# A change to a kernel

A Trainium2 kernel in raw Bass. Each change is traced through the code before it is run; then its result is given, and at the end why.

## The inputs

From the reference program:

~~~python
D_MODEL = 1024
BATCH = 1
SEQ = 256
DEPTH = 4
N_MIXERS = 3
HEAD_DIM = 64
RMS_EPS = 1e-6
NSA_HEADS = 16
NSA_GROUPS = 4
NSA_REP = NSA_HEADS // NSA_GROUPS
NSA_KV = NSA_GROUPS * HEAD_DIM
CMP_BLOCK = 32
CMP_STRIDE = 16
CMP_HIDDEN = 256
SLC_BLOCK = 64
SLC_TOPK = 16
WINDOW = 512
WIN_QBLOCK = 128
NSA_Q_CHUNK = 64
NSA_IN = NSA_HEADS * HEAD_DIM + 6 * NSA_KV + 3 * NSA_HEADS
NSA_SPLITS = [NSA_HEADS * HEAD_DIM + i * NSA_KV for i in range(7)]
MOBA_HEADS = 16
MOBA_BLOCK = 256
MOBA_TOPK = 3
MOBA_Q_CHUNK = 32
CONV_WIDTH = 3
D_FF = -(-8 * D_MODEL // (3 * 256)) * 256
DEPTH_2 = 2
GRID_W = 64
CTX_LEN = 256
Q_BLOCK = 128
ROPE_THETA = 10000.0
LN_EPS = 1e-5
D_FF_2 = 4 * D_MODEL
MLA_HEADS = 8
MLA_Q_RANK = 512
MLA_KV_RANK = 256
MLA_NOPE = 128
MLA_ROPE = 64
MLA_V = 128
NA_HEADS = 16
NA_HEAD_DIM = D_MODEL // NA_HEADS
NA_WIN_ROWS = 8
NA_WIN_COLS = 16
GQA_HEAD_DIM = 128
GQA_Q_HEADS = D_MODEL // GQA_HEAD_DIM
GQA_KV_HEADS = GQA_Q_HEADS // 4
def setup_inputs(seed=0):
    out = dict(first_inputs(seed))
    for name, value in second_inputs(seed + 1).items():
        if name != "x":
            out[name + "_2"] = value
    return out
def setup_inputs(seed=0):
    import zlib
    import numpy as np
    out = dict(_drawn_inputs(seed))
    spreads = {}
    factors = {'norm_final': 3.011,
     'nsa_cmp_pos_k': 6.396,
     'mla_q_norm_2': 8.0,
     'mla_kv_norm_2': 8.0,
     'na_b_qkv_2': 8.0,
     'na_rpb_2': 8.0}
    for name, (base, spread) in spreads.items():
        noise = np.random.default_rng([zlib.crc32(name.encode()), seed]).standard_normal(out[name].shape)
        drawn = base * np.exp(spread * noise) if base else spread * noise
        out[name] = __import__('jax').numpy.asarray(drawn.astype(out[name].dtype))
    for name, factor in factors.items():
        out[name] = (out[name] * factor).astype(out[name].dtype)
    return out
~~~

## The kernel

This version passes the check below. Parts that the changes do not touch are left out, as marked.

~~~python
from contextlib import ExitStack
import concourse.bass as bass
from concourse import mybir
from concourse.alu_op_type import AluOpType as ALU
import numpy as np
ACT = mybir.ActivationFunctionType
F32 = mybir.dt.float32
F32R = mybir.dt.float32r
AX_X = mybir.AxisListType.X
P = 128
D = 1024
S = 256
KD = D // P
# ... lines 14 to 20 left out
FT = D_FF // P
MLA_H, NOPE, ROPE, MLA_V, Q_RANK, KV_RANK = 8, 128, 64, 128, 512, 256
QR, KR = Q_RANK // P, KV_RANK // P
# ... lines 24 to 27 left out
ALPHA = float(np.float32((2.0 * 2) ** 0.25))
NEG = -1e30
ADA_CHUNKS = 6
MOD_TILES = 2 * ADA_CHUNKS * KD
LAT = slice(S, 2 * S)
CTX = slice(0, S)
ALL = slice(0, 2 * S)
TILES = 16
UC = TILES * P
HALF_FT = FT // 2
SMALL_UNIT = 2 * P + 2 * HD + KD * 3 * HEADS
PROGRAM = [("nsa", 0), ("ffn", 0), ("moba", 0), ("ffn", 1), ("conv", 0), ("ffn", 2), ("nsa", 1), ("ffn", 3),
           ("enter", 0), ("mla", 0), ("mlp", 0), ("na", 0), ("mlp", 1)]
WIDTHS = {
# ... lines 42 to 52 left out
SLOTS = 3
LAZY = 3
ADA_GATE = [j for j in range(LAZY + 1, FT) if j % 3 != 0]
ADA_DOWN = range(3)
ADA_EARLY = 4 * (len(ADA_GATE) + len(ADA_DOWN))
ADA_MLP = [1, 1, 1, 1, 2, 2, 2, 2] * 3 + [0] * 8
def _stream():
    units = [(stage, arg, j) for stage, arg in PROGRAM for j in range(len(WIDTHS[stage]))]
    stream, ada = [("weights", n) for n in range(SLOTS)], 0
# ... lines 62 to 87 left out
    SMALL[_name] = slice(_at, _at + _width)
    _at += _width
# ... lines 90 to 96 stand in the diff
def halves(width):
    cut = -(-width // (2 * P)) * P
    return slice(0, cut), slice(cut, width)
def program(nc, weights, small, x_t, c_rows, ctx_t, na_bias, na_bv, out_t):
    with ExitStack() as ctx:
        def sem(name):
            return ctx.enter_context(nc.semaphore(name))
        def sb(name, shape, dt=F32):
            return ctx.enter_context(nc.sbuf_tensor(name, shape, dt))
# ... lines 106 to 109 left out
        X = sb("X", [P, KD, 2 * S])
        a_hi = sb("a_hi", [P, KD, 2 * S], F32R)
        a_lo = sb("a_lo", [P, KD, 2 * S], F32R)
# ... lines 113 to 119 left out
        v_sb = sb("v_sb", [P, 4, D])
        pe_sb = sb("pe_sb", [P, 5, 2 * S])
        p_ring = sb("p_ring", [P, 3, 2 * S])
        t_ring = sb("t_ring", [P, 2, 2 * S])
        sm = sb("sm", [P, N_SMALL])
        mod = sb("mod", [P, MOD_TILES, 2])
# ... lines 126 to 129 left out
        recip = sb("recip", [P, 4, 4])
        mod_g, mod_b = sb("mod_g", [P, KD, 2]), sb("mod_b", [P, KD, 2])
        alpha_g, alpha_b = sb("alpha_g", [P, KD]), sb("alpha_b", [P, KD])
        spare = sb("spare", [P, 1])
# ... lines 134 to 139 stand in the diff
        sq_sum = p_ring[:, 0, 0:S]
        rstd = p_ring[:, 2, :]
# ... lines 142 to 148 stand in the diff
        CMP_BANK = (7, 4)
        CMP_SUM = (5, 6)
        MEAN, TOK, SPREAD = 4, 5, 6
        def col(name, i=0, n=1):
            return sm[:, SMALL[name].start + i:SMALL[name].start + i + n]
        ident, ones = col("ident", 0, P), col("ones", 0, P)
        small_loaded, x_loaded = sem("small_loaded"), sem("x_loaded")
        landed = [sem(f"landed{i}") for i in range(SLOTS)]
# ... lines 157 to 166 stand in the diff
                                          "recip", "spread")}
        recip_ready, spread_done = sem("recip_ready"), sem("spread_done")
        centered, x_norm = sem("centered"), sem("x_norm")
        normed, norm_hi, operand = sem("normed"), sem("norm_hi"), sem("operand")
# ... lines 171 to 173 left out
        att = {n: {e: sem(f"{n}_{e}") for e in ("s_ready", "s_taken", "exp_done", "p_ready", "t_ready",
                                                "t_taken", "pv_done", "o_hi", "o_ready")}
               for n in ("nsa0", "nsa1", "moba0", "mla0", "na0")}
        nsa = [{e: sem(f"{e}{j}") for e in ("shifted", "blocks", "blocks_hi", "blocks_ready", "gelu", "gelu_t", "gelu_ready", "cmp_scores",
# ... lines 178 to 184 stand in the diff
            if n > 0:
                eng.wait_ge(s, n)
        def raw(u, c):
            return w_raw[:, u % SLOTS, c]
        def unit(cnt, rings):
            u, made = cnt.next("unit"), []
            for j, ring in enumerate(rings):
                p = cnt.next(ring)
                last = j == len(rings) - 1
                made.append((BANK[ring] + p % 2, p,
                             (unit_done, u + 1) if last else (mid_ready, cnt.next("mid") + 1)))
            return u, made
        def half(e):
            return slice(HD * e, HD * e + HD)
        def causal_pair(tile, q_tile, k_tile, v_of, first, last, gate_at=None, cmp=None):
# ... lines 200 to 265 left out
        PAIR_SLOTS = 3
# ... lines 267 to 289 left out
        c_act = [X[:, KD // 2 * j:KD // 2 * (j + 1), CTX] for j in range(2)]
        ada_w = pe_sb[:, 1:5, :].rearrange("p (s a) n -> p s (a n)", s=2)
# ... lines 292 to 299 stand in the diff
        HALVES = [(CTX, 1), (LAT, 0)]
        conv_z, conv_out = (v_sb[:, 2 * h:2 * h + 2, :].rearrange("p a (b t) -> p (a b) t", b=4) for h in range(2))
        norm_slot = [p_ring[:, 2, S * h:S * h + S] for h in range(2)]
        def mods(layer, chunk, k, s):
            j = (layer * ADA_CHUNKS + chunk) * KD + k
            return mod[:, j, s:s + 1]
# ... lines 306 to 330 left out
        def _(pe):
            cnt = Counts()
            n = dict(sq=0, tile=0, hid=0, ln=0, res=0, recip=0, unit=None, fresh=None)
            def mm(out, stationary, moving, start, stop):
                return nc.tensor.matmul(out, stationary, moving, start=start, stop=stop)
            def begin(u):
                wait(pe, lo_split, 2 * u + 1)
                n["unit"] = u
# ... lines 339 to 343 left out
            def fm_tile(out, slot, tile, x, start, stop):
                c = slice(tile * P, tile * P + P)
                weights_at(c)
                xh, xl = x
                mm(out, w_hi[:, slot, c], xh, start, False)
                mm(out, w_hi[:, slot, c], xl, False, False)
                return mm(out, w_lo[:, slot, c], xh, False, stop)
# ... lines 351 to 368 left out
            def start_product(ring, p):
                wait(pe, taken[ring], p - 1)
            def fm_unit(rings, xs, tile_at=None, each=False, between=None):
                u, made = start_unit(rings)
                T = xs[0][0].shape[-1]
# ... lines 374 to 391 left out
            def tm_unit(xs_of, halves, width, ncols):
                u, made = start_unit("D" * len(halves))
                for (bank, p, (ready, _)), (tt, c0) in zip(made, halves):
                    start_product("D", p)
                    tm(ps[:, bank, 0:ncols], u % SLOTS, lambda k: slice(k * width + c0, k * width + c0 + ncols),
# ... lines 397 to 407 stand in the diff
                for j in range(S // P):
                    last = mm(ps[:, STAT, j:j + 1], sq_sum[:, j * P:(j + 1) * P], ones[:, 0:1], True, True)
                last.then_inc(sum_done, 1)
            def residual_spread():
                n["recip"] += 1
                pe.wait_ge(recip_ready, n["recip"])
                for j in range(S // P):
                    last = mm(ps[:, STAT, j * P:(j + 1) * P], stat[:, j:j + 1].to_broadcast([P, P]), ident, True, True)
                last.then_inc(spread_done, 1)
# ... lines 417 to 421 left out
            def operands(nk=KD):
                n["fresh"] = n["tile"]
                n["tile"] += nk
            def operand_at(k):
                if n["fresh"] is not None:
                    pe.wait_ge(operand, n["fresh"] + k + 1)
# ... lines 428 to 434 stand in the diff
                    fm_unit(rings, xs)
            def out_units(src, tile_ready, between=None, begun=0):
                for i in range(begun, 4):
                    fm_unit("DD", src, None if i else lambda k: pe.wait_ge(tile_ready, k + 1), i == 0,
                            between if i == 1 else None)
# ... lines 440 to 487 left out
                            last = nc.tensor.matmul(ps[rows, o, q], v, moving, start=it["first"] and j == 0,
                                                    stop=j == len(it["pv"]) - 1, skip_group_check=True)
                        last.then_inc(a["pv_done"], 1)
            def pair_attention(name, src, beside):
                a, items = att[name], ITEMS[name]
                N, W = len(items), WIDTH[name]
# ... lines 494 to 503 left out
                            last = fm_tile(ps[:, bank, 0:S], out["unit"] % SLOTS, j * KD + k, src[k], k == 0, k == KD - 1)
# ... lines 505 to 543 left out
                                last = nc.tensor.matmul(ps[half(e), o, q], v, moving, start=it["first"] and j == 0,
                                                        stop=j == many - 1, skip_group_check=True)
# ... lines 546 to 655 left out
            def run_ffn(i):
# ... lines 657 to 664 left out
                def down():
# ... lines 666 to 669 left out
                    for h, u in enumerate((u0, u1)):
                        if h == 1:
                            begin(u1)
                            pe.wait_ge(hid_ready, n["hid"])
                        xs = [(hid_hi[:, f * S:(f + 1) * S], hid_lo[:, f * S:(f + 1) * S])
                              for f in range(h * HALF_FT, (h + 1) * HALF_FT)]
# ... lines 676 to 700 stand in the diff
                fm_unit("A" * 8, ckv)
# ... lines 702 to 744 left out
            for stage_name, arg in PROGRAM:
                run[stage_name](arg)
# ... lines 747 to 753 stand in the diff
            def split(u):
                wait(act, landed[u % SLOTS], 16 * (u // SLOTS + 1))
                for c in halves(UNIT_WIDTHS[u]):
                    nc.scalar.copy(w_hi[:, u % SLOTS, c], raw(u, c)).then_inc(hi_split, 1)
            def ahead(u):
                if u + 2 < U:
                    split(u + 2)
            def next_unit(rings):
                return unit(cnt, rings)
            def drain(dst, made, rows=slice(0, P), func=None, **kw):
                bank, p, (ready, count) = made
                wait(act, ready, count)
                src = ps[rows, bank, 0:dst.free_size()]
# ... lines 767 to 791 stand in the diff
                    n["tile"] += 1
                    nc.scalar.activation(a_hi[:, k, CTX], X[:, k, LAT], ACT.Copy, scale=gain[:, k:k + 1]).then_inc(norm_hi, 1)
                wait(act, res_acc, r - 1)
                nc.scalar.activation(t_ring[:, r % 2, 0:S], X[:, k, LAT], ACT.Square).then_inc(res_sq, 1)
            def residual_tile(made, k, gain, ring="D"):
# ... lines 797 to 801 left out
            def residual_deviation():
                n["sum"] += 1
                act.wait_ge(sum_done, n["sum"])
                nc.scalar.activation(stat[:, 0:S // P], ps[:, STAT, 0:S // P], ACT.Sqrt, bias=col("rms_eps"), scale=1.0 / D
                                     ).then_inc(std_ready, 1)
# ... lines 807 to 907 left out
            def skip(rings, times=1):
                for _ in range(times):
                    u, _ = next_unit(rings)
                    ahead(u)
# ... lines 912 to 981 left out
            def run_conv(_):
# ... lines 983 to 989 left out
                mixer_ends(col("norm_ffn", 2 * KD, KD))
# ... lines 991 to 996 stand in the diff
                    gated = p_ring[:, made[0][1] % 2, 0:S]
                    if j < LAZY:
                        act.wait_ge(taken["A"], made[0][1] + 1)
# ... lines 1000 to 1011 left out
                d0 = cnt.n["D"]
                def down():
# ... lines 1014 to 1062 stand in the diff
            def run_mlp(i):
                cols, T = (ALL, 2 * S) if i == 0 else (LAT, S)
# ... lines 1065 to 1108 left out
            for stage_name, arg in PROGRAM:
                run[stage_name](arg)
# ... lines 1111 to 1117 stand in the diff
                n["step"] += 1
            def sync():
                dve.wait_ge(dve_step, n["step"])
            def minus(out, a, b):
                return v.tensor_tensor(out, a, b.bitcast(F32), ALU.subtract)
            def split(u):
                for j, c in enumerate(halves(UNIT_WIDTHS[u])):
                    wait(dve, hi_split, 2 * u + j + 1)
                    minus(w_lo[:, u % SLOTS, c], raw(u, c), w_hi[:, u % SLOTS, c]).then_inc(lo_split, 1)
            def ahead(u):
                if u + 2 < U:
                    split(u + 2)
            def next_unit(rings):
                return unit(cnt, rings)
            def skip(rings, times=1):
                for _ in range(times):
                    u, _ = next_unit(rings)
                    ahead(u)
            def ready(made):
                bank, p, (s_, c) = made
                wait(dve, s_, c)
                return bank
            def ada_tile():
# ... lines 1141 to 1144 left out
                for s_ in range(2):
                    wait(dve, ada_sum, 2 * a + 4 + s_)
# ... lines 1147 to 1157 stand in the diff
                v.reciprocal(stat[:, :], stat[:, :]).then_inc(recip_ready, 1)
                n["spread"] += 1
                dve.wait_ge(spread_done, n["spread"])
            def norm_row():
                residual_deviation()
                step(v.tensor_copy(r_row[:, :], ps[:, STAT, 0:S]))
                sync()
# ... lines 1165 to 1171 left out
            def scaled(made, dst, ring="A"):
                bank = ready(made)
                return v.tensor_tensor(dst, ps[:, bank, 0:S], r_row[:, :], ALU.mult).then_inc(taken[ring], 1)
            def scaled_unit(dst):
                u, made = next_unit("AA")
# ... lines 1177 to 1206 stand in the diff
                    next_layer, chunk, op_cols, res_cols = then
                    j = (next_layer * ADA_CHUNKS + chunk) * KD
                    shift, scale = mod[:, j:j + KD, :], mod[:, j + KD:j + 2 * KD, :]
# ... lines 1210 to 1232 left out
                        v.tensor_tensor(squares, t_ring[:, 0, 0:T], t_ring[:, 1, 0:T], ALU.add).then_inc(ln["added"], 2)
                        return
                    dve.wait_ge(ln["added"], r0 + k)
                    v.tensor_tensor(squares, squares, t_ring[:, k % 2, 0:T], ALU.add).then_inc(ln["added"], 1)
# ... lines 1237 to 1311 left out
                dve.wait_ge(x_norm, n["norm"])
# ... lines 1313 to 1321 stand in the diff
                wait(dve, res_acc, r)
                v.tensor_tensor(sq_sum, sq_sum, t_ring[:, r % 2, 0:S], ALU.add).then_inc(res_acc, 1)
# ... lines 1324 to 1337 left out
            def pair_attention(name, beside=None, bias=False):
                a, items = att[name], ITEMS[name]
                N, W = len(items), WIDTH[name]
# ... lines 1341 to 1550 left out
            def run_conv(_):
# ... lines 1552 to 1558 left out
                    v.tensor_tensor(c, ps[:, ready(made[0]), 0:S], r_sq, ALU.mult).then_inc(taken["A"], 1)
                    bank = ready(made[1])
                    dve.wait_ge(taken["A"], made[0][1] + 1)
                    v.tensor_tensor(conv_z[:, k, :], ps[:, bank, 0:S], c, ALU.mult).then_inc(taken["D"], 1)
# ... lines 1563 to 1585 left out
                        v.tensor_tensor(y, ps[:, bank, 0:S], y, ALU.mult).then_inc(taken["D"], 1)
# ... lines 1587 to 1590 left out
                    ahead(u)
# ... lines 1592 to 1597 stand in the diff
                    t0 = n["tile"]
# ... lines 1599 to 1621 left out
                        v.tensor_tensor(y, y, gated, ALU.mult).then_inc(taken["D"], 1)
# ... lines 1623 to 1625 left out
                        v.tensor_tensor(y, ps[:, bank, 0:S], gated, ALU.mult).then_inc(taken["D"], 1)
# ... lines 1627 to 1640 left out
                def down(k):
# ... lines 1642 to 1646 left out
                    v.tensor_tensor(x, ps[:, bank, 0:S], x, ALU.add).then_inc(taken["D"], 1)
                    if k < KD - 1:
                        ahead(u1)
                    raw_low(k, gain)
# ... lines 1651 to 1678 stand in the diff
                v.tensor_tensor(turned, ps[:, bank, LAT], col("sin", 0, S), ALU.mult).then_inc(taken["D"], 1)
                step(v.tensor_tensor(dst[:, LAT], dst[:, LAT], col("cos", 0, S), ALU.mult))
                sync()
                dve.wait_ge(taken["D"], made[1] + 1)
# ... lines 1683 to 1714 stand in the diff
            def run_mlp(i):
                cols, T = (ALL, 2 * S) if i == 0 else (LAT, S)
# ... lines 1717 to 1753 left out
                            v.tensor_tensor(y_acc[:, k, 0:T], ps[:, bank, 0:T], y_acc[:, k, 0:T], ALU.add).then_inc(taken["D"], 1)
# ... lines 1755 to 1770 left out
            def run_na(_):
# ... lines 1772 to 1780 left out
                pair_attention("na0", lambda i: value_unit(3) if i == 0 else None, bias=True)
# ... lines 1782 to 1789 stand in the diff
    t = w.reshape(kt, P, m, mt, P).transpose(2, 1, 3, 0, 4)
# ... lines 1791 to 1799 left out
    for stage_name, j in PROGRAM:
# ... lines 1801 to 1903 left out
    bias = np.asarray(rpb)[:, dr, dc]
# ... lines 1905 to 1910 left out
    units, ada_units = _units(i), iter(_ada_units(i))
    weights = np.zeros((P, len(STREAM), UC), np.float32)
    for at, (kind, _) in enumerate(STREAM):
# ... lines 1914 to 1931 left out
~~~

## The check

Each version is built for the chip and then run in the instruction-level simulator with its race detector on. The run must end, and the outputs must be finite and agree with the reference within bounds. A version can fail by a data race, a semaphore race, a deadlock, NaN or inf, wrong values, a read of memory that it has not written, or a refusal by the build. The simulator fills memory that was never written with NaN and refuses most reads of bytes that still belong to an earlier tile.

## Change 1, to the kernel above

~~~diff
--- before.py
+++ after.py
@@ -90,7 +90,7 @@
 N_SMALL = _at
 class Counts:
     def __init__(self):
-        self.n = {"unit": 0, "ada": 0, "A": 0, "D": 0, "mid": 0, "hid": 0, "relu": 2, "res": 0}
+        self.n = {"unit": 0, "ada": 0, "A": 0, "D": 0, "E": 0, "mid": 0, "hid": 0, "relu": 2, "res": 0}
     def next(self, name):
         self.n[name] += 1
         return self.n[name] - 1
@@ -134,6 +134,7 @@
         stat = sb("stat", [P, S // P])
         r_row = sb("r_row", [P, S])
         ln_stat = sb("ln_stat", [P, 3, 4])
+        low_stat = sb("low_stat", [P, 2, 4])
         cmp_max = sb("cmp_max", [P, 2 * HEADS])
         cmp_sum = sb("cmp_sum", [P, 2 * HEADS])
         q_sb, k_sb = qk[:, 0:KD], qk[:, KD:2 * KD]
@@ -142,7 +143,7 @@
         ln_sum, ln_sq = p_ring[:, 2, :], p_ring[:, 1, :]
         y_acc = q_sb
         ps = ctx.enter_context(nc.psum_tensor("ps", [P, 8, 512], F32))
-        BANK = {"A": 0, "D": 2}
+        BANK = {"A": 0, "D": 2, "E": 4}
         products = ps[:, 5:7, :].rearrange("p a (b n) -> p (a b) n", n=S)
         STAT, S0, T0, O0 = 7, 0, 3, 5
         PAIR_S, PAIR_T, PAIR_O = ((0, 1), (6, 7)), (4, 5), (2, 3)
@@ -157,10 +158,9 @@
         hi_split, lo_split = sem("hi_split"), sem("lo_split")
         unit_done = sem("unit_done")
         mid_ready = sem("mid_ready")
-        taken = {r: sem(f"taken_{r}") for r in "AD"}
+        taken = {r: sem(f"taken_{r}") for r in "ADE"}
         c_loaded, c_late_loaded, ada_landed = sem("c_loaded"), sem("c_late_loaded"), [sem("ada_landed0"), sem("ada_landed1")]
         ada_sum, c_late_ready = sem("ada_sum"), sem("c_late_ready")
-        sq_ready, sq_used = sem("sq_ready"), sem("sq_used")
         res_sq, res_acc, sum_done = sem("res_sq"), sem("res_acc"), sem("sum_done")
         std_ready = sem("std_ready")
         ln = {e: sem(f"ln_{e}") for e in ("pair", "shift", "squared", "added", "summed", "mean", "totals", "var", "std",
@@ -178,7 +178,8 @@
                                             "cmp_shifted", "cmp_exp", "cmp_p", "cmp_t", "cmp_t_taken")}
                for j in range(2)]
         conv_hi, conv_ready = sem("conv_hi"), sem("conv_ready")
-        ctx_loaded, rope_ready = sem("ctx_loaded"), sem("rope_ready")
+        ctx_loaded, rope_ready, mods_ready = sem("ctx_loaded"), sem("rope_ready"), sem("mods_ready")
+        low = {e: sem(f"low_{e}") for e in ("squared", "totals", "std", "recip", "spread")}
         bias_loaded = [sem(f"bias_loaded{i}") for i in range(4)]
         bv_loaded, stored, x_final = sem("bv_loaded"), sem("stored"), sem("x_final")
         def wait(eng, s, n):
@@ -292,8 +293,12 @@
         p_cmp = k_sb[:, 6:8, :].rearrange("p a n -> p (a n)")
         cq_hi, cq_lo = (h[:, 0:QR * 2 * S].rearrange("p (k t) -> p k t", k=QR) for h in (hid_hi, hid_lo))
         ckv_hi, ckv_lo = (h[:, QR * 2 * S:(QR + KR) * 2 * S].rearrange("p (k t) -> p k t", k=KR) for h in (hid_hi, hid_lo))
-        cq_raw = v_sb[:, 0:2, :].rearrange("p a (b t) -> p (a b) t", b=2)
-        ckv_raw = v_sb[:, 2, :].rearrange("p (b t) -> p b t", b=2)
+        low_row = [p_ring[:, 1, :], p_ring[:, 2, :]]
+        low_sq = [k_sb[:, 0, :], k_sb[:, 1, :]]
+        turn_cos, turn_sin = k_sb[:, 2, 0:S], k_sb[:, 2, S:2 * S]
+        LOW_TOK, LOW_SPREAD = 7, 6
+        LOW_RANK = (QR, KR)
+        ctx_raw = q_sb[:, 0:KD // 2, :].rearrange("p a (b t) -> p (a b) t", b=2)
         mlp_hi, mlp_lo = (h[:, 0:KD * 2 * S].rearrange("p (k t) -> p k t", k=KD) for h in (hid_hi, hid_lo))
         by_hi, by_lo = (h[:, 0:KD * S].rearrange("p (k t) -> p k t", k=KD) for h in (hid_hi, hid_lo))
         conv_z = v_sb[:, 0:2, :].rearrange("p a (b t) -> p (a b) t", b=4)
@@ -397,11 +402,6 @@
                        xs_of(tt)).then_inc(ready, 1)
             def parts(hi, lo, cols=LAT):
                 return [(hi[:, k, cols], lo[:, k, cols]) for k in range(hi.shape[1])]
-            def sum_squares(nk, T):
-                for k in range(nk):
-                    pe.wait_ge(sq_ready, n["sq"] + k + 1)
-                    mm(ps[:, STAT, 0:T], ones, t_ring[:, (n["sq"] + k) % 2, 0:T], k == 0, k == nk - 1).then_inc(sq_used, 1)
-                n["sq"] += nk
             def residual_sums():
                 n["res"] += KD
                 pe.wait_ge(res_acc, n["res"])
@@ -428,7 +428,7 @@
                     if n["fresh"] + k + 1 == n["tile"]:
                         n["fresh"] = None
             def drained():
-                for r in "AD":
+                for r in "ADE":
                     wait(pe, taken[r], cnt.n[r])
             def pairs(rings, xs, units):
                 for _ in range(units):
@@ -676,25 +676,50 @@
                         fm(ps[:, bank, 0:S], u % SLOTS, 0, xs, h == 0, h == 1).then_inc(unit_done, 1)
                 for _ in range(KD):
                     down()
-                if i == 3:
-                    residual_sums()
-                    residual_spread()
             def run_enter(_):
                 pass
+            def by_stream(rings, hook):
+                units = [unit(cnt, r) for r in rings]
+                for c in (CTX, LAT):
+                    xs = parts(a_hi, a_lo, c)
+                    operands()
+                    for first, (u, made) in zip([True, False, False], units):
+                        if c == CTX:
+                            begin(u)
+                            for j, (_, p, _) in enumerate(made):
+                                start_product(rings[units.index((u, made))][j], p)
+                        order = [(k, j) for k in range(KD) for j in range(2)] if first else [(k, j) for j in range(2) for k in range(KD)]
+                        for k, j in order:
+                            if first and j == 0:
+                                operand_at(k)
+                            bank, p, (ready, _) = made[j]
+                            last = fm_tile(ps[:, bank, c], u % SLOTS, j * KD + k, xs[k], k == 0, k == KD - 1)
+                            if c == LAT and k == KD - 1:
+                                last.then_inc(ready, 1)
+                            if c == CTX and first and j == 1:
+                                hook(k)
+            def low_sums(i):
+                pe.wait_ge(taken["DE"[i]], cnt.n["DE"[i]])
+                for j in range(4):
+                    last = mm(ps[:, LOW_TOK, 4 * i + j:4 * i + j + 1], low_sq[i][:, j * P:(j + 1) * P], ones[:, 0:1], True, True)
+                last.then_inc(low["totals"], 1)
+            def low_spread(i):
+                pe.wait_ge(low["recip"], i + 1)
+                for j in range(4):
+                    last = mm(ps[:, LOW_SPREAD, j * P:(j + 1) * P], low_stat[:, i, j:j + 1].to_broadcast([P, P]), ident, True, True)
+                last.then_inc(low["spread"], 1)
             def run_mla(_):
-                operands()
-                a = parts(a_hi, a_lo, ALL)
-                for _ in range(2):
-                    fm_unit("AA", a)
-                fm_unit("AA", a)
-                sum_squares(QR, 2 * S)
-                fm_unit("AD", a)
-                sum_squares(KR, 2 * S)
+                by_stream(["AA", "DD", "EE"], norm_at)
+                low_sums(0)
+                fm_unit("AD", parts(a_hi, a_lo, ALL))
+                low_spread(0)
+                low_sums(1)
                 operands(QR)
                 cq = parts(cq_hi, cq_lo, ALL)
+                fm_unit("AAAA", cq)
+                low_spread(1)
                 for _ in range(2):
                     fm_unit("AAAA", cq)
-                fm_unit("AAAA", cq)
                 fm_unit("DDDD", cq)
                 operands(KR)
                 ckv = parts(ckv_hi, ckv_lo, ALL)
@@ -747,7 +772,7 @@
         @block.scalar
         def _(act):
             cnt = Counts()
-            n = dict(sq=0, std=0, sum=0, tile=0, normed=0, ln=0, norm=0, step=0)
+            n = dict(sq=0, std=0, sum=0, tile=0, normed=0, ln=0, norm=0, low=0, step=0)
             def step(ins):
                 ins.then_inc(act_step, 1)
                 n["step"] += 1
@@ -767,25 +792,11 @@
                 if len(dst.shape) == 3:
                     src = src.rearrange("p (a b) -> p a b", a=dst.shape[1])
                 nc.scalar.activation(dst, src, func or ACT.Copy, **kw).then_inc(taken["A"], 1)
-            def squares(nk, src, T, ready):
-                for k in range(nk):
-                    s_, c = ready(k)
-                    wait(act, s_, c)
-                    wait(act, sq_used, n["sq"] + k - 1)
-                    nc.scalar.activation(t_ring[:, (n["sq"] + k) % 2, 0:T], src(k), ACT.Square).then_inc(sq_ready, 1)
-                n["sq"] += nk
-            def deviation(T, dim, eps):
-                act.wait_ge(sq_used, n["sq"])
-                nc.scalar.activation(rstd[:, 0:T], ps[:, STAT, 0:T], ACT.Sqrt, bias=col(eps), scale=1.0 / dim
-                                     ).then_inc(std_ready, 1)
             def high_tile(dst, src):
                 n["normed"] += 1
                 n["tile"] += 1
                 act.wait_ge(normed, n["normed"])
                 nc.scalar.copy(dst, src).then_inc(norm_hi, 1)
-            def high_tiles(nk, dst, T):
-                for k in range(nk):
-                    high_tile(dst(k), p_ring[:, k % 2, 0:T])
             def raw_tile(k, gain):
                 r = cnt.next("res")
                 if gain is not None:
@@ -991,6 +1002,8 @@
             def run_ffn(i):
                 h0 = cnt.n["hid"]
                 gain = col("norm_mix", (i + 1) * KD, KD) if i < 3 else None
+                if i == 3:
+                    act.dma_start(ctx_raw, ctx_t.rearrange("(k p) t -> p k t", p=P)).then_inc(ctx_loaded, 16)
                 def gate_up(j):
                     u, made = next_unit("AD")
                     h = cnt.next("hid")
@@ -1014,49 +1027,69 @@
                     skip("")
                     u, [made] = next_unit("D")
                     residual_tile(made, made[1] - d0, gain)
+                    if i == 3:
+                        context_tile(made[1] - d0)
                     return u
+                def context_tile(k):
+                    if k == 0:
+                        act.wait_ge(ctx_loaded, 16)
+                        act.wait_ge(mods_ready, 1)
+                    wait(act, operand, n["tile"] - 1)
+                    nc.scalar.activation(norm_slot[k % 2], ctx_raw[:, k, :], ACT.Identity, bias=mods(0, 0, k, 1), scale=mods(0, 1, k, 1)
+                                         ).then_inc(normed, 1)
+                    high_tile(a_hi[:, k, CTX], norm_slot[k % 2])
                 for _ in range(KD - 2):
                     ahead(down())
-                if i == 3:
-                    act.wait_ge(ada_sum, 2 * ADA_EARLY + 4)
-                    act.dma_start(X[:, :, CTX], ctx_t.rearrange("(k p) t -> p k t", p=P)).then_inc(ctx_loaded, 16)
                 ahead(down())
                 ready_sqrt()
                 u = down()
                 ahead(u)
                 residual_deviation()
             def run_enter(_):
-                if PROGRAM[-1][0] != "enter":
-                    high_tiles(KD, lambda k: a_hi[:, k, ALL], 2 * S)
-                    n["norm"] += KD
+                split(cnt.n["unit"] + 2)
+                for k in range(KD):
+                    n["norm"] += 1
+                    act.wait_ge(x_norm, n["norm"])
+                    wait(act, operand, n["tile"] - 1)
+                    nc.scalar.activation(norm_slot[k % 2], X[:, k, LAT], ACT.Identity, bias=mods(0, 0, k, 0), scale=mods(0, 1, k, 0)
+                                         ).then_inc(normed, 1)
+                    high_tile(a_hi[:, k, LAT], norm_slot[k % 2])
             def run_mla(_):
                 for j in range(2):
                     act.dma_start(c_late[j][:, :], c_rows[:, j]).then_inc(c_late_loaded, 16)
-                a0 = cnt.n["A"]
-                for i in range(3):
-                    u, made = next_unit("AA")
+                added = []
+                def low_tiles(made, ring, dst, gain):
                     for m in range(2):
-                        drain(cq_raw[:, 2 * i + m, :] if i < 2 else ckv_raw[:, m, :], made[m])
-                    ahead(u)
-                squares(QR, lambda k: cq_raw[:, k, :], 2 * S, lambda k: (taken["A"], a0 + k + 1))
-                deviation(2 * S, Q_RANK, "rms_eps")
-                high_tiles(QR, lambda k: cq_hi[:, k, :], 2 * S)
+                        bank, p, (s_, count) = made[m]
+                        wait(act, s_, count)
+                        n["tile"] += 1
+                        nc.scalar.activation(dst[:, m, :], ps[:, bank, :], ACT.Copy, scale=gain[:, m:m + 1]).then_inc(norm_hi, 1)
+                        if n["low"] >= 2:
+                            r, q = added[n["low"] - 2]
+                            act.wait_ge(taken[r], q)
+                        nc.scalar.activation(t_ring[:, n["low"] % 2, :], ps[:, bank, :], ACT.Square).then_inc(low["squared"], 1)
+                        added.append((ring, p + 1))
+                        n["low"] += 1
+                def low_deviation(i):
+                    act.wait_ge(low["totals"], i + 1)
+                    nc.scalar.activation(low_stat[:, i, :], ps[:, LOW_TOK, 4 * i:4 * i + 4], ACT.Sqrt, bias=col("rms_eps"),
+                                         scale=1.0 / (P * LOW_RANK[i])).then_inc(low["std"], 1)
+                u, made = next_unit("AA")
+                low_tiles(made, "A", cq_hi[:, 0:2, :], col("q_norm", 0, 2))
+                u, made = next_unit("DD")
+                ahead(u)
+                low_tiles(made, "D", cq_hi[:, 2:4, :], col("q_norm", 2, 2))
+                u, made = next_unit("EE")
+                ahead(u)
+                low_tiles(made, "E", ckv_hi, col("kv_norm", 0, 2))
+                low_deviation(0)
                 u, made = next_unit("AD")
                 drain(pe_sb[:, 4, :], made[0])
                 ahead(u)
-                squares(KR, lambda k: ckv_raw[:, k, :], 2 * S, lambda k: (taken["A"], a0 + QR + k + 1))
-                deviation(2 * S, KV_RANK, "rms_eps")
-                high_tiles(KR, lambda k: ckv_hi[:, k, :], 2 * S)
-                for i in range(3):
-                    u, made = next_unit("AAAA")
-                    for m in range(4):
-                        drain(q_sb[:, 4 * i + m, :] if i < 2 else pe_sb[:, m, :], made[m])
-                    ahead(u)
+                low_deviation(1)
+                skip("AAAA", 3)
                 skip("DDDD")
-                u, made = next_unit("A" * 8)
-                for h in range(MLA_H):
-                    drain(k_sb[:, h, :], made[h])
-                ahead(u)
+                skip("A" * 8)
                 skip("D" * 8)
                 attention("mla0")
                 layer_units(ALL, 2 * S, 0, (HALVES, ALL))
@@ -1111,7 +1144,7 @@
         @block.vector
         def _(dve):
             cnt = Counts()
-            n = dict(std=0, spread=0, tile=0, ln=0, step=0, norm=0, silu=0, last=False)
+            n = dict(std=0, spread=0, tile=0, ln=0, step=0, norm=0, silu=0, low=0)
             v = nc.vector
             def step(ins):
                 ins.then_inc(dve_step, 1)
@@ -1147,11 +1180,6 @@
                     c = c_act[s_] if a < ADA_EARLY else c_late[s_].rearrange("p (a b) -> p a b", b=S)
                     v.tensor_tensor_reduce(products, ada_w[:, a % 2, :].rearrange("p (a b) -> p a b", b=S), c, 1.0, 0.0,
                                            ALU.mult, ALU.add, mod[:, a, s_:s_ + 1]).then_inc(ada_sum, 1)
-            def reciprocal_deviation(T):
-                n["std"] += 1
-                dve.wait_ge(std_ready, n["std"])
-                step(v.reciprocal(rstd[:, 0:T], rstd[:, 0:T]))
-                sync()
             def residual_deviation():
                 n["std"] += 1
                 dve.wait_ge(std_ready, n["std"])
@@ -1177,30 +1205,16 @@
                 for m in range(2):
                     scaled(made[m], dst(m))
                 return u
-            def operand_tiles(nk, make, hi, lo, T):
-                for k in range(nk + 1):
-                    if k < nk:
-                        wait(dve, operand, n["tile"] + max(k - 1, 0))
-                        make(k, p_ring[:, k % 2, 0:T]).then_inc(normed, 1)
-                    if k >= 1:
-                        dve.wait_ge(norm_hi, n["tile"] + k)
-                        minus(lo(k - 1), p_ring[:, (k - 1) % 2, 0:T], hi(k - 1)).then_inc(operand, 1)
-                n["tile"] += nk
             def finish_mods(j0, j1):
                 step(v.tensor_tensor(mod[:, j0:j1, :], mod[:, j0:j1, :], col("ada_b", j0, j1 - j0).unsqueeze(2).to_broadcast([P, j1 - j0, 2]),
                                      ALU.add))
-            def scale_mods(layer, chunk):
+            def scale_mods(layer, chunk, done=None):
                 j = (layer * ADA_CHUNKS + chunk) * KD
-                step(v.tensor_scalar(mod[:, j:j + KD, :], mod[:, j:j + KD, :], 1.0, None, ALU.add))
-            def modulate(layer, chunk, cols):
-                parts = HALVES if cols == ALL else [(LAT, 0)]
-                T = S * len(parts)
-                def make(k, t):
-                    for i, (c, s_) in enumerate(parts):
-                        last = v.tensor_scalar(t[:, i * S:(i + 1) * S], X[:, k, c], mods(layer, chunk + 1, k, s_),
-                                               mods(layer, chunk, k, s_), ALU.mult, ALU.add)
-                    return last
-                operand_tiles(KD, make, lambda k: a_hi[:, k, cols], lambda k: a_lo[:, k, cols], T)
+                ins = v.tensor_scalar(mod[:, j:j + KD, :], mod[:, j:j + KD, :], 1.0, None, ALU.add)
+                if done is None:
+                    step(ins)
+                else:
+                    ins.then_inc(done, 1)
             def layer_units(res, cols, T, gname, bname, layer, then=None, first="D"):
                 g, b = col(gname, layer * KD, KD), col(bname, layer * KD, KD)
                 if then:
@@ -1313,9 +1327,6 @@
                 for k in range(KD):
                     step(v.tensor_scalar(X[:, k, res_cols], X[:, k, res_cols], alpha_g[:, k:k + 1], alpha_b[:, k:k + 1],
                                          ALU.mult, ALU.add))
-            def scale_residual(cols):
-                for k in range(KD):
-                    step(v.tensor_scalar(X[:, k, cols], X[:, k, cols], ALPHA, None, ALU.mult))
             def add_square():
                 r = cnt.next("res")
                 wait(dve, res_sq, r + 1)
@@ -1592,6 +1603,10 @@
                 mixer_ends(col("norm_ffn", 2 * KD, KD))
             def run_ffn(i):
                 norm_row()
+                if i == 3:
+                    finish_mods(0, 2 * KD)
+                    sync()
+                    scale_mods(0, 1, mods_ready)
                 h0 = cnt.n["hid"]
                 gain = col("norm_mix", (i + 1) * KD, KD) if i < 3 else None
                 def normalized(tiles):
@@ -1651,28 +1666,34 @@
                     add_square()
                     if k == KD - 1:
                         ahead(u1)
+                    if i == 3:
+                        n["tile"] += 1
+                        dve.wait_ge(norm_hi, n["tile"])
+                        minus(a_lo[:, k, CTX], norm_slot[k % 2], a_hi[:, k, CTX]).then_inc(operand, 1)
                 for k in range(KD):
                     down(k)
                     if k in ADA_DOWN:
                         ada_tile()
-                if i == 3:
-                    residual_deviation()
             def run_enter(_):
+                norm_row()
+                split(cnt.n["unit"] + 2)
+                for k in range(KD + 1):
+                    if k < KD:
+                        v.scalar_tensor_tensor(X[:, k, LAT], X[:, k, LAT], col("norm_final", k), r_row[:, :], ALU.mult, ALU.mult
+                                               ).then_inc(x_norm, 1)
+                        n["norm"] += 1
+                    if k >= 1:
+                        n["tile"] += 1
+                        dve.wait_ge(norm_hi, n["tile"])
+                        minus(a_lo[:, k - 1, LAT], norm_slot[(k - 1) % 2], a_hi[:, k - 1, LAT]).then_inc(operand, 1)
+                dve.wait_ge(ada_sum, 2 * ADA_EARLY + 4)
+                finish_mods(2 * KD, ADA_EARLY)
+                sync()
+                scale_mods(0, 4)
+                dve.wait_ge(x_norm, n["norm"])
                 for k in range(KD):
-                    v.scalar_tensor_tensor(X[:, k, LAT], X[:, k, LAT], col("norm_final", k), ps[:, STAT, 0:S], ALU.mult, ALU.mult
-                                           ).then_inc(x_final if n["last"] else x_norm, 1)
-                if n["last"]:
-                    return
-                n["norm"] += KD
-                dve.wait_ge(ctx_loaded, 16)
-                dve.wait_ge(ada_sum, 2 * ADA_EARLY + 4)
-                finish_mods(0, ADA_EARLY)
-                sync()
-                for chunk in (1, 4):
-                    scale_mods(0, chunk)
-                sync()
-                dve.wait_ge(x_norm, n["norm"])
-                modulate(0, 0, ALL)
+                    step(v.tensor_scalar(X[:, k, LAT], X[:, k, LAT], ALPHA, None, ALU.mult))
+                    step(v.tensor_scalar(X[:, k, CTX], ctx_raw[:, k, :], ALPHA, None, ALU.mult))
             def rope(dst, made, done):
                 turned = p_ring[:, 0, 0:S]
                 bank = ready(made)
@@ -1683,32 +1704,84 @@
                 v.tensor_tensor(dst[:, LAT], dst[:, LAT], turned, ALU.add).then_inc(rope_ready, 1)
                 dve.wait_ge(rope_ready, done)
             def run_mla(_):
-                scale_residual(ALL)
-                skip("AA", 3)
-                def compressed_norm(raw, gain, nk, hi, lo):
-                    reciprocal_deviation(2 * S)
-                    operand_tiles(nk, lambda k, t: v.scalar_tensor_tensor(t, raw[:, k, :], col(gain, k), rstd, ALU.mult, ALU.mult),
-                                  lambda k: hi[:, k, :], lambda k: lo[:, k, :], 2 * S)
-                compressed_norm(cq_raw, "q_norm", QR, cq_hi, cq_lo)
+                def low_tiles(i, made, ring, hi, lo, gain):
+                    for m in range(2):
+                        bank = ready(made[m])
+                        n["tile"] += 1
+                        n["low"] += 1
+                        dve.wait_ge(norm_hi, n["tile"])
+                        dve.wait_ge(low["squared"], n["low"])
+                        v.scalar_tensor_tensor(lo[:, m, :], ps[:, bank, :], gain[:, m:m + 1], hi[:, m, :].bitcast(F32),
+                                               ALU.mult, ALU.subtract).then_inc(operand, 1)
+                        dve.wait_ge(operand, n["tile"])
+                        if m == 1:
+                            dve.wait_ge(taken[ring], made[0][1] + 1)
+                        v.tensor_tensor(low_sq[i], low_sq[i], t_ring[:, (n["low"] - 1) % 2, :], ALU.add).then_inc(taken[ring], 1)
+                    dve.wait_ge(taken[ring], made[1][1] + 1)
+                def low_recip(i):
+                    dve.wait_ge(low["std"], i + 1)
+                    v.reciprocal(low_stat[:, i, :], low_stat[:, i, :]).then_inc(low["recip"], 1)
+                def low_rows(i):
+                    dve.wait_ge(low["spread"], i + 1)
+                    step(v.tensor_copy(low_row[i], ps[:, LOW_SPREAD, :]))
+                    sync()
+                for i in range(2):
+                    step(v.memset(low_sq[i], 0.0))
+                sync()
+                u, made = next_unit("AA")
+                low_tiles(0, made, "A", cq_hi[:, 0:2, :], cq_lo[:, 0:2, :], col("q_norm", 0, 2))
+                u, made = next_unit("DD")
+                ahead(u)
+                low_tiles(0, made, "D", cq_hi[:, 2:4, :], cq_lo[:, 2:4, :], col("q_norm", 2, 2))
+                u, made = next_unit("EE")
+                ahead(u)
+                low_tiles(1, made, "E", ckv_hi, ckv_lo, col("kv_norm", 0, 2))
+                low_recip(0)
                 u, made = next_unit("AD")
-                dve.wait_ge(operand, n["tile"])
                 dve.wait_ge(taken["A"], cnt.n["A"])
                 rope(pe_sb[:, 4, :], made[1], 1)
                 ahead(u)
-                compressed_norm(ckv_raw, "kv_norm", KR, ckv_hi, ckv_lo)
-                skip("AAAA", 3)
+                low_rows(0)
+                low_recip(1)
+                step(v.tensor_tensor(turn_cos, col("cos", 0, S), low_row[0][:, LAT], ALU.mult))
+                step(v.tensor_tensor(turn_sin, col("sin", 0, S), low_row[0][:, LAT], ALU.mult))
+                for i in range(2):
+                    u, made = next_unit("AAAA")
+                    for m in range(4):
+                        bank = ready(made[m])
+                        v.tensor_tensor(q_sb[:, 4 * i + m, :], ps[:, bank, :], low_row[0], ALU.mult).then_inc(taken["A"], 1)
+                    ahead(u)
+                    if i == 0:
+                        low_rows(1)
+                u, made = next_unit("AAAA")
+                sync()
+                for m in range(4):
+                    bank = ready(made[m])
+                    step(v.tensor_tensor(pe_sb[:, m, CTX], ps[:, bank, CTX], low_row[0][:, CTX], ALU.mult))
+                    v.tensor_tensor(pe_sb[:, m, LAT], ps[:, bank, LAT], turn_cos, ALU.mult).then_inc(taken["A"], 1)
+                ahead(u)
                 a_end = cnt.n["A"]
                 u, made = next_unit("DDDD")
+                sync()
                 for m in range(4):
-                    dve.wait_ge(taken["A"], a_end - 4 + m + 1)
-                    rope(pe_sb[:, m, :], made[m], m + 2)
+                    turned = p_ring[:, 0, m % 2 * S:(m % 2 + 1) * S]
+                    bank = ready(made[m])
+                    v.tensor_tensor(turned, ps[:, bank, LAT], turn_sin, ALU.mult).then_inc(taken["D"], 1)
+                    dve.wait_ge(taken["A"], a_end)
+                    dve.wait_ge(taken["D"], made[m][1] + 1)
+                    v.tensor_tensor(pe_sb[:, m, LAT], pe_sb[:, m, LAT], turned, ALU.add).then_inc(rope_ready, 1)
                 ahead(u)
-                skip("A" * 8)
+                u, made = next_unit("A" * 8)
+                for h in range(MLA_H):
+                    bank = ready(made[h])
+                    v.tensor_tensor(k_sb[:, h, :], ps[:, bank, :], low_row[1], ALU.mult).then_inc(taken["A"], 1)
+                ahead(u)
                 u, made = next_unit("D" * 8)
                 for i, m in enumerate(made):
                     bank = ready(m)
                     tt, c = divmod(i, 2)
-                    v.tensor_copy(v_sb[:, tt, 512 * c:512 * c + 512], ps[:, bank, :]).then_inc(taken["D"], 1)
+                    v.tensor_scalar(v_sb[:, tt, 512 * c:512 * c + 512], ps[:, bank, :], low_stat[:, 1, tt:tt + 1], None, ALU.mult
+                                    ).then_inc(taken["D"], 1)
                 ahead(u)
                 attention("mla0")
                 layer_units((0, 2), ALL, 2 * S, "ln1_g", "ln1_b", 0, (0, 3, ALL, ALL))
@@ -1782,8 +1855,7 @@
                 layer_units((1, 2), LAT, S, "ln1_g", "ln1_b", 1, (1, 3, LAT, LAT), "A")
             dve.wait_ge(small_loaded, 16)
             run = dict(nsa=run_nsa, ffn=run_ffn, moba=run_moba, conv=run_conv, enter=run_enter, mla=run_mla, mlp=run_mlp, na=run_na)
-            for at, (stage_name, arg) in enumerate(PROGRAM):
-                n["last"] = at == len(PROGRAM) - 1
+            for stage_name, arg in PROGRAM:
                 run[stage_name](arg)
 def _tiles(w, kt, mt):
     m = w.shape[1] // (P * mt)
~~~

### Trace

1. Hunks in order.
 - Ring "E" on banks 4 and 5, with `taken_E`.
 - `low_stat` [P,2,4], 32 bytes per partition.
 - `sq_ready`/`sq_used` go; `mods_ready` and five `low_*` semaphores come.
 - `cq_raw`/`ckv_raw` go. `low_row` is p_ring 1 and 2; `low_sq` is k_sb 0 and 1; `turn_cos`/`turn_sin` is k_sb 2; `ctx_raw` is q_sb 0..3.
 - PE: residual sums and spread leave ffn 3; `by_stream`, `low_sums`, `low_spread` enter.
 - ACT: context tiles in ffn 3, latent tiles in enter, `low_tiles`, and skips in place of drains.
 - DVE: mods finished early, low parts, row scaling at PSUM evacuation, no `n["last"]`.

2. Are mods 0..15 complete at the start of ffn 3? FT = 22, and `ADA_GATE` is 4,5,7,8,10,11,13,14,16,17,19,20, 12 entries. With 3 down entries, `ADA_EARLY` = 60 at 15 per ffn, so 45 tiles precede ffn 3. Each tile waits `ada_sum` at 2a+4+s_; a=44, s_=1 waits 93, far beyond the first 16 tiles. `finish_mods(0, 2 * KD)`, `sync()`, then `scale_mods(0, 1, mods_ready)`. ACT waits `mods_ready` 1. Ordered.

3. `c_act` is X CTX, read until a=59. The context DMA now targets q_sb. X CTX is written only after `dve.wait_ge(ada_sum, 2 * ADA_EARLY + 4)`. ACT waits `ctx_loaded` before reading `ctx_raw`; DVE reads it after `norm_hi` counts that follow that wait. Whether a late nsa1 access to q_sb meets the DMA cannot be read from the printed lines.

4. Context tiles. With base b, tile k waits `operand` b+k-1, so tile k-2 has left `norm_slot[k % 2]`. For k=0 and 1 there is no earlier user among these tiles; k=7 waits b+6. Could DVE and ACT block each other? DVE `ahead(u1)` in down(k) waits for ACT's split, which follows context_tile(k); that tile needs DVE only through tile k-2. The square needs only earlier adds. No cycle. `norm_slot` is p_ring 2, while `sq_sum` and `gated` are in p_ring 0 and 1.

5. Enter. Both ACT and DVE split U0+2, where U0 is the first mla unit; the last ffn `ahead` split U0+1. The slot is that of U0-1, whose product DVE took, as ACT waited to see in `residual_tile`. PE needs only U0 for the hooks. ACT's sqrt waits `sum_done`, and DVE waits `spread_done`; both come from PE's CTX pass, which of the operands needs only the eight context ones. `norm_at` itself is in left-out lines. Its name and the removed calls fit sums followed by spread.
 X latent k is written with `x_norm`; ACT reads it after that. The ALPHA scaling follows the wait for the eighth `norm_hi`, so no ACT read is overtaken.

6. `by_stream`. `units.index((u, made))` finds the tuple by u. CTX writes columns 0:256 with start at k=0 and stop at k=7; LAT later starts on 256:512 of the same bank. The Trainium skill's PSUM page says a start clears bits, not data, and the CTX group is already closed. Ready fires only on LAT k=7: mid for j=0 and unit_done for j=1, in unit order. Operand counts are 8 and 8, matching two `operands()` calls.

7. Bank 5 was product scratch. PE reaches E only after the eighth context operand, issued by DVE after the last early `ada_tile`; the passing `make` likewise signalled two writes by the last, but the direct support is that the Vector queue is strict FIFO and E comes much later in PE order.

8. `low_tiles`. ACT does Copy and Square of a bank; DVE waits `norm_hi` and `low["squared"]` before reading it, so ACT and DVE do not collide. The t_ring reuse at n=2 waits `added[0]`, at n=5 `added[3]`. The `low_sq` read-after-write waits `taken` at m=1, and each call ends on the second count; the memset is synced. The subtract has one PSUM input and one SBUF input, legal.

9. Semaphore race on `taken["A"]`? DVE increments AA; ACT then drains AD's A. PE issues AD after `low_sums(0)`, which waits `taken["D"]`, incremented by DVE after both A counts. DVE then waits `cnt.n["A"]` before its own A increments. Ordered.

10. Banks 7 and 6. `low_sums(1)` follows `low_spread(0)`, which waits recip 1, which follows ACT's read of bank 7. `low_spread(1)` waits recip 2, issued after `low_rows(0)` with its sync. Deadlock? PE's first AAAA needs DVE drains; DVE needs std 2, from totals 2, signalled before AAAA. DVE's `low_rows(1)` comes after that unit is taken, and PE runs `low_spread(1)` then. It closes.

11. ACT now does `skip("AAAA", 3)` without waiting on products. Can `split` overwrite w_hi under PE? Skip of U0+4 splits U0+6 into the slot of U0+3; totals 2 comes after that unit. Skip of U0+5 splits U0+7 into the slot of U0+4, perhaps still streaming. The only printed guard is `wait(act, landed[...])`; the weight DMA's condition is left out. If it waits `unit_done`, this closes; if only `lo_split`, it races. ACT's `skip` takes `times`, and DVE's `scaled_unit` takes A products in other stages, which suggests, without proving, that ACT already skips such units. Open, leaning safe.

12. Values. The gain goes into hi and lo, and squares are of ungained values with 1/(P*rank), 1/512 and 1/256. q and pe are multiplied by row 0, k by row 1, v by token column `low_stat[:, 1, tt]`; key rope stays unnormalised. Sin and cos carry row 0 once each. All match.

13. Reuse. `turn_cos` in k_sb 2 is last read before k_sb is filled, and DVE's wait on `taken["A"]` for `a_end` covers those reads. `low_sq` was read by PE before spread 2. Turned halves alternate and wait `taken["D"]`; the base pe values wait `a_end`. `rope_ready` still totals 5.

14. Weighing. No printed line shows a certain failure. The riskiest accesses are the w_hi rewrites under ACT's skips (left-out loader) and the DMA into q_sb. The riskiest access whose guard is printed is the low operand subtract, closed by `dve.wait_ge(low["squared"], n["low"])`. The forecast is a pass, with a data race as the alternative.

Verdict before the run: it passes the check (chance of passing: 71 in 100).

### Result

The version passed the check.

## Why change 1 passed

A near version failed with a data race:

~~~text
PsumBankConflict: PSUM bank conflict (core 0): DVE READ(ps) and the earlier Activation READ(ps) both use PSUM bank 0, partitions 0-31, and nothing orders them: the earlier instruction is Activation instruction #1154 and engine DVE is only synchronized with Activation instructions through #1153.
Prior Instruction I-20662 : ACT Activation out=[dt.float32@t_ring_set:[[1024, 128], [1, 512]]] in=[dt.float32@ps_set:[[4096, 128], [1, 512]], 0, 1, 0] func=ActivationFunctionType.Square  update:S[low_squared]++1
[cut]
~~~

From that version to this one (the hunks that bear on the fault; 8 others are left out):

~~~diff
--- before.py
+++ after.py
@@ -1755,9 +1709,9 @@
                         bank = ready(made[m])
                         n["tile"] += 1
+                        n["low"] += 1
                         dve.wait_ge(norm_hi, n["tile"])
+                        dve.wait_ge(low["squared"], n["low"])
                         v.scalar_tensor_tensor(lo[:, m, :], ps[:, bank, :], gain[:, m:m + 1], hi[:, m, :].bitcast(F32),
                                                ALU.mult, ALU.subtract).then_inc(operand, 1)
-                        n["low"] += 1
-                        dve.wait_ge(low["squared"], n["low"])
                         dve.wait_ge(operand, n["tile"])
                         if m == 1:
~~~

The most fragile spot is `low_tiles`, where ACT and DVE both read each PSUM product. ACT reads it twice: the Copy increments `norm_hi`, then the Square increments `low["squared"]`. DVE waits for both, `dve.wait_ge(norm_hi, n["tile"])` and `dve.wait_ge(low["squared"], n["low"])`, before its `scalar_tensor_tensor` reads the same bank.

In the near version the second wait stood after that read. Only the Copy was then ordered before DVE. The message shows this: DVE READ(ps) meets Activation #1154, a Square with `update:S[low_squared]++1`, while DVE is synchronized only through #1153. The part of the message shown prints no DVE instruction. It is the `scalar_tensor_tensor`: in the near version that is the only DVE read of PSUM between the wait on `norm_hi` and the wait on `low["squared"]`. Eight other hunks of that diff are not printed.

The deciding rule is in the message and agrees with the Trainium skill's PSUM page: two engines on one bank and quadrant at once collide, even when both only read. On a chip the near version would risk PSUM_COLLISION and wrong read data (not run). Here `n["low"] += 1` precedes the wait, so the counts run 1 to 6 over six tiles. ACT can go on to the next tile, but that lies in another bank: the ring's other bank, or a bank of the next ring.

The trace in hindsight. The forecast was right. Step 8 decided it: it pairs `norm_hi` and `low["squared"]` with the two ACT reads, and step 14 names that subtract and its guard, the very line the near version had misplaced. Recounted: 12 + 3 = 15 mod tiles per ffn and 60 in all; context tile k waits b+k-1; `rope_ready` totals 5.

Steps 3, 5 and 11 rested on left-out lines: late nsa users of `q_sb`, the body of `norm_at`, and the weight loader's condition. The pass settles these for the simulated run. It shows no race on `w_hi` or `q_sb`, but not which line orders them. Step 11's "leaning safe" was a guess that held.

To carry over. When a change makes one engine read a PSUM bank twice and another engine read it too, check that the second engine waits for the last of the two reads before its own, since reads against reads also collide.
